# A change to a kernel

A Trainium2 kernel in Tile. Each change is traced through the code before it is run; then its result is given, and at the end why.

## The inputs

From the reference program:

~~~python
D_MODEL = 1024
BATCH = 1
SEQ = 1024
DEPTH = 1
GRID_W = 64
CTX_LEN = 256
NA_HEADS = 8
NA_DH = 64
NA_W = NA_HEADS * NA_DH
NA_KH = 8
NA_KW = 16
GDN_HEADS = 4
GDN_DK = 128
GDN_DV = 128
GDN_W = GDN_HEADS * GDN_DV
GDN_QKV_W = 2 * GDN_HEADS * GDN_DK + GDN_W
GDN_CHUNK = 64
CONV_K = 5
ROPE_AXIS_DIM = GDN_DK // 2
ROPE_BASE = 10000.0
EPS = 1e-6
MIX_W = NA_W + GDN_W
IN_WIDTHS = (NA_W, NA_W, NA_W, NA_W, GDN_QKV_W, GDN_W, 2 * GDN_HEADS, 2 * GDN_HEADS)
IN_DIM = sum(IN_WIDTHS)
IN_SPLITS = tuple(int(s) for s in np.cumsum(IN_WIDTHS)[:-1])
kernel_name = 'hybrid_natten_gdn_diffusion_block'
_drawn_inputs = setup_inputs
def setup_inputs(seed: int = 0) -> dict:
    key = jax.random.key(seed)
    ks = jax.random.split(key, 16)
    f32 = jnp.float32
    nrm = lambda kk, shape, s: jax.random.normal(kk, shape, f32) * s
    x = nrm(ks[0], (BATCH, SEQ, D_MODEL), 1.0)
    c = nrm(ks[1], (BATCH, D_MODEL), 1.0)
    ctx = nrm(ks[2], (BATCH, CTX_LEN, D_MODEL), 1.0)
    c_ctx = nrm(ks[3], (D_MODEL,), 1.0)
    w_ada = nrm(ks[4], (DEPTH, D_MODEL, 3 * D_MODEL), 0.5 * D_MODEL ** -0.5)
    b_ada = nrm(ks[5], (DEPTH, 3 * D_MODEL), 0.01)
    g_pre = 1.0 + nrm(ks[6], (DEPTH, D_MODEL), 0.02)
    g_post = 1.0 + nrm(ks[7], (DEPTH, D_MODEL), 0.02)
    w_in = nrm(ks[8], (DEPTH, D_MODEL, IN_DIM), D_MODEL ** -0.5)
    conv_w = nrm(ks[9], (DEPTH, CONV_K, GDN_QKV_W), CONV_K ** -0.5)
    rpb = nrm(ks[10], (DEPTH, NA_HEADS, 2 * NA_KH - 1, 2 * NA_KW - 1), 0.1)
    A_log = jnp.log(jax.random.uniform(ks[11], (DEPTH, 2, GDN_HEADS), f32, 1.0, 16.0))
    dt = jnp.exp(jax.random.uniform(ks[12], (DEPTH, 2, GDN_HEADS), f32,
                                    math.log(1e-3), math.log(1e-1)))
    dt_bias = dt + jnp.log(-jnp.expm1(-dt))
    gdn_norm_w = 1.0 + nrm(ks[13], (DEPTH, GDN_DV), 0.02)
    w_out = nrm(ks[14], (DEPTH, MIX_W, D_MODEL), MIX_W ** -0.5)
    return {'x': x, 'c': c, 'ctx': ctx, 'c_ctx': c_ctx, 'w_ada': w_ada, 'b_ada': b_ada,
            'g_pre': g_pre, 'g_post': g_post, 'w_in': w_in, 'conv_w': conv_w, 'rpb': rpb,
            'A_log': A_log, 'dt_bias': dt_bias, 'gdn_norm_w': gdn_norm_w, 'w_out': w_out}
def setup_inputs(seed=0):
    import zlib
    import numpy as np
    out = dict(_drawn_inputs(seed))
    spreads = {}
    factors = {'b_ada': 4.821, 'g_pre': 6.551, 'g_post': 8.0, 'rpb': 8.0, 'gdn_norm_w': 8.0}
    for name, (base, spread) in spreads.items():
        noise = np.random.default_rng([zlib.crc32(name.encode()), seed]).standard_normal(out[name].shape)
        drawn = base * np.exp(spread * noise) if base else spread * noise
        out[name] = jnp.asarray(drawn.astype(out[name].dtype))
    for name, factor in factors.items():
        out[name] = (out[name] * factor).astype(out[name].dtype)
    return out
~~~

## The kernel

This version passes the check below. Parts that the changes do not touch are left out, as marked.

~~~python
import math
from contextlib import ExitStack
import ml_dtypes
import numpy as np
import concourse.bass as bass
import concourse.tile as tile
from concourse import mybir
from concourse._compat import with_exitstack
F32 = mybir.dt.float32
F32R = mybir.dt.float32r
I32 = mybir.dt.int32
AF = mybir.ActivationFunctionType
ALU = mybir.AluOpType
AX = mybir.AxisListType
PSUM = bass.MemoryType.PSUM
DRAM = bass.MemoryType.DRAM
P = 128
D = 1024
S = 1024
CT = 256
KC = 8
EPS = 1e-6
NEG = -1.0e30
NCOLS = (24, 32, 32, 24)
KCOL0 = (0, 8, 24, 40)
GCOL0 = (8, 0, 0, 0)
CTYPE = (0, 1, 1, 2)
GW = 497
RPB_FRONT = 136
RPB_LEN = 136 + 3720 + 136
SKEW = RPB_LEN + 240
# ... lines 32 to 70 left out
MOFF = {}
# ... lines 72 to 76 left out
MTOT = _o
W_PARTS = ([((1288, 248), (4096, 16)), ((0, P), (512, P)), ((1024, 264),)]
           + [((c, P),) for c in [1536] + [P * j + o for j in range(1, 4) for o in (0, 512, 1536)]
              + [2048 + P * j for j in range(12)] + [3584 + P * j for j in range(4)]])
W_OFF = {}
# ... lines 82 to 85 left out
def by_partition(w):
    return w.reshape(KC, P, -1).transpose(1, 0, 2)
# ... lines 88 to 111 left out
def bc(ap, shape):
    return ap.to_broadcast(shape)
MERGES = "0l 0t 1l 0z 0u 1t 0w 2l 0e 1z 1u 2t 1w 3l 1e 2z 2u 3t 2w 2e 3z 3u 3w 3e"
W_ORDER = [0, 3, 1, 2, 4, 5, 6, 7]
class K:
    def __init__(self, tc, I, out, dbg=None):
        self.tc, self.nc, self.I, self.out = tc, tc.nc, I, out
        self.dbg = dbg or {}
        self.na_first = None
        self.gm = {}
        self.gate = self.last_pe = self.last_hh = None
        self.seq = False
    def order(self, r, before):
        self.tc.add_manual_dep(r.ins, before, mybir.DependencyInfo(mybir.DependencyClass.NoSync,
                               mybir.DependencyReason.DATA), reason="order on a queue")
    def mm(self, *a, **k):
        r = self.nc.tensor.matmul(*a, **k)
        if self.seq:
            self.pe(r)
    def load(self, dst, src, gate=None):
        r = self.nc.sync.dma_start(dst, src)
        self.last_load = r.ins.name
        gate = gate or self.gate
        if gate:
            self.order(r, gate)
    def dump(self, name, ap):
        if name in self.dbg:
            self.nc.sync.dma_start(self.dbg[name], ap)
    def rsqrt(self, pool, x, n, tag, eps):
        y = pool.tile([P, n], F32, name=f"rq_y_{tag}", tag=f"rq_y{n}")
        self.nc.gpsimd.tensor_scalar(y, x, eps, None, ALU.add)
        self.nc.gpsimd.tensor_tensor(y, y, bc(self.mhalf, [P, n]), ALU.pow)
        return y
    def setup(self, ctx):
        tc, nc, I = self.tc, self.nc, self.I
        self.cp = ctx.enter_context(tc.tile_pool(name="cp", bufs=1, side="left"))
        self.dp = ctx.enter_context(tc.tile_pool(name="dp", bufs=1, space=DRAM))
        cp = self.cp
        c128 = cp.tile([P, 3 * P + 2], F32, name="c128")
# ... lines 151 to 155 left out
        self.cols = cp.tile([P, 117], F32, name="cols")
        self.gg_dram = self.dp.tile([1, D], F32, name="gg_dram")
        self.nwh = cp.tile([P, 1], F32, name="nwh")
        self.ones = cp.tile([P, 1], F32, name="ones")
        nc.gpsimd.memset(self.ones, 1.0)
        self.mhalf = cp.tile([P, 1], F32, name="mhalf")
        nc.gpsimd.memset(self.mhalf, -0.5)
    def phase0(self):
        tc, nc, I = self.tc, self.nc, self.I
        cp = self.cp
        self.hh = self.hp.tile([P, KC, S], F32R, name="hh")
        self.hl = self.hp.tile([P, KC, S], F32R, name="hl")
        self.chh = self.hp.tile([P, KC, CT], F32R, name="chh")
        self.chl = self.hp.tile([P, KC, CT], F32R, name="chl")
        np_, vp, ps = self.np, self.vp, self.ps
        self.v_dram = self.dp.tile([4, 64, 4, 512], F32, name="v_dram")
        self.gates = np_.tile([P, 10, 16], F32, name="gates")
        self.vcx = np_.tile([P, 2, 512], F32, name="vcx")
        with tc.tile_pool(name="p0", bufs=1, side="right", reuse_waits="tile") as p0:
            vt = p0.tile([P, P], F32, name="vt")
            nc.sync.dma_start(vt[:117], I["vecs"])
            pv = ps.tile([P, 512], F32, name="pv", tag="ta", bufs=3)
# ... lines 178 to 181 left out
            th = p0.tile([P, 16], F32, name="th")
            sc = self.sc = self.np.tile([P, 8, 32], F32, name="sc")
# ... lines 184 to 188 left out
            ss = p0.tile([P, 4], F32, name="ss")
            raw = p0.tile([P, KC, 512], F32, name="raw")
            xt = {}
            g0, g1 = [2, 3, 4, 5], [6, 7, 8, 9]
            def chain(dst, src):
                self.load(dst, src)
                self.gate = self.last_load
            def load_x(t):
                x = p0.tile([P, D], F32, name=f"x{t}", tag="x", bufs=4)
                chain(x, I["x"][(t - 2) * P:(t - 1) * P, :])
                sq = p0.tile([P, D], F32, name=f"sq{t}", tag="sq", bufs=1)
                nc.scalar.activation(sq, x, AF.Square, accum_out=ss[:, t - 2:t - 1])
                xt[t] = x
            def norms(ts, rb, ss):
                n = len(ts)
                r = self.rsqrt(p0, ss, n, f"x{ts[0]}", D * EPS)
                rr = p0.tile([P, D], F32, name=f"rr{ts[0]}", tag="sq", bufs=1).rearrange("p (a b) -> p a b", b=P)
                nc.vector.tensor_scalar(rr[:, :n, :], bc(r[:, :n].unsqueeze(2), [P, n, P]), float(D) ** 0.5, None, ALU.mult)
                pt = ps.tile([P, 512], F32, name=f"prr{ts[0]}", tag="tb", bufs=2)
                for i in range(n):
                    nc.tensor.transpose(pt[:, i * P:(i + 1) * P], rr[:, i, :], self.ident)
                nc.scalar.copy(rb, pt[:, :n * P])
            def turn(t, k):
                tag, bufs = (("ta", 3), ("pj", 3))[k > 0]
                pt = ps.tile([P, 4, P], F32, name=f"pt{t}_{k}", tag=tag, bufs=bufs)
                for i in range(4):
                    nc.tensor.transpose(pt[:, i, :], xt[t][:, (k + i) * P:(k + i + 1) * P], self.ident)
                return pt
            def modulate(rw, hi, lo, k, w, rb, alt=True):
                m = hi.shape[-1]
                a, b = am[:, k, w:w + 1], ab[k // 2][:, 0, k % 2, w:w + 1]
                nc.vector.scalar_tensor_tensor(rw, rw, a, rb[:, :m], ALU.mult, ALU.mult)
                if k % 2 and alt:
                    nc.scalar.activation(rw, rw, AF.Identity, bias=b)
                    nc.scalar.copy(hi, rw)
                    nc.gpsimd.tensor_tensor(lo, rw, hi.bitcast(F32), ALU.subtract)
                else:
                    self.last_hh = nc.scalar.activation(hi, rw, AF.Identity, bias=b).ins.name
                    nc.vector.scalar_tensor_tensor(lo, rw, b, hi.bitcast(F32), ALU.add, ALU.subtract)
# ... lines 228 to 231 left out
            rbt = lambda nm: p0.tile([P, 512], F32, name=f"rb{nm}", tag="rb", bufs=2)
            rb = rbt("a")
            am = p0.tile([P, 8, 2], F32, name="am")
            ab = []
            wt = {c: p0.tile([P, KC, 2 * P], F32R, name=f"wqk_{c}") for c in "hl"}
            wv = ([], [])
            wqk = [tuple([w[:, k, P * i:P * i + P] for k in range(KC)] for w in wt.values()) for i in range(2)]
            at = lambda nm, tag, b: ps.tile([P, 512], F32, name=nm, tag=tag, bufs=b)
            pvs = {t: at(f"pv{t}_1", "pj" if t < 5 else "ta", 3) for t in g0}
            pqk = [at(f"p{c}0_0", "ta", 3) for c in "qk"]
            def ada(q):
                par = at(f"par{q}", "tb", 2)
                for k2 in range(0, KC, 2):
                    wa = p0.tile([P, 2, 2, 256], F32, name=f"wada{q}{k2}", tag="wada", bufs=7)
# ... lines 246 to 259 left out
                rows = p0.tile([P, 512], F32, name=f"rows{q}", tag="rows", bufs=1)
# ... lines 261 to 267 left out
                abh = p0.tile([P, 2, 2, 2], F32, name=f"ab{q}")
# ... lines 269 to 276 left out
            def products(q):
                ks = range(2 * q, 2 * q + 2)
                for t in g0:
                    self.mm_tok(pvs[t][:, :264], wv, 0, 264, self.nat_tok(t - 2), ks)
                    if t % 2:
                        yield
                for i in range(2):
                    self.mm_qk(pqk[i], wqk[i], i, 0, ks)
            def load_rows(src, nm, ss, tag, bufs):
                for i in range(src.shape[0] // P):
                    x = p0.tile([P, D], F32, name=f"xr{nm}{i}", tag=tag, bufs=bufs)
                    chain(x, src[i * P:i * P + P, :])
                    self.order(nc.scalar.activation(x, x, AF.Square, accum_out=ss[:, i:i + 1]), self.last_hh)
            def load_t(src, nm, tag, bufs, kk):
                r = []
                for k in range(0, KC, kk):
                    w = p0.tile([P, kk, D // kk], F32, name=f"xt{nm}{k}", tag=tag, bufs=bufs)
                    chain(w, src[:, k:k + kk, :])
                    r.extend(w[:, j, :] for j in range(kk))
                return r
            def gate_w(c0):
                w = [p0.tile([P, KC, P], F32, name=f"wg{c0}{c}", tag="wada", bufs=7).bitcast(F32R) for c in "hl"]
                for k in (0, 4):
                    self.load_w(self.wp, c0, P, f"gz{c0}{k}", load=chain, ks=range(k, k + 4), dst=[v[:, k:k + 4, :] for v in w])
                return [[v[:, k, :] for k in range(KC)] for v in w]
# ... lines 302 to 310 left out
            ss1, ssc = (p0.tile([P, n], F32, name=f"ss{n}_") for n in (4, 2))
# ... lines 312 to 352 left out
        self.g_dram = self.dp.tile([P, SKEW], F32, name="g_dram")
# ... lines 354 to 358 left out
    def res_gate(self, cv, ps, q):
        nc, I = self.nc, self.I
        n = 256 * q
        st = lambda nm: self.wp.tile([P, 512], F32, name=nm, tag="st", bufs=4)
        par = ps.tile([P, 512], F32, name=f"parg{q}", tag="ta", bufs=3)[:, :256]
# ... lines 364 to 372 left out
        rows = cv.tile([P, 256], F32, name=f"growg{q}", tag="grow", bufs=1)
# ... lines 374 to 378 left out
        pg = ps.tile([P, 512], F32, name=f"pg{q}", tag="ta", bufs=3)
# ... lines 380 to 383 left out
    def load_w(self, pool, c0, n, tag, bufs=(3, 4, 4), halves=2, load=None, ks=None, dst=None):
# ... lines 385 to 387 left out
        for k0 in [ks[0]] if ks else range(0, KC, kk):
            wt = lambda c, dt, nb: pool.tile([P, 528], dt, name=f"w{c}_{tag}_{k0}", tag=f"w{c}", bufs=nb)[
# ... lines 390 to 403 left out
    def mm_chan(self, ps, w, hh, hl, t0, n, perm=False, ks=range(KC)):
        nc = self.nc
        his, los = w
        for k in ks:
            wh, wl = his[k], los[k]
            xh, xl = hh[:, k, t0:t0 + n], hl[:, k, t0:t0 + n]
            if perm:
                xh, xl = (v.rearrange("p (a t c) -> p t a c", a=8, t=4) for v in (xh, xl))
            self.mm(ps, wh, xh, start=(k == 0), stop=False)
            self.mm(ps, wh, xl, start=False, stop=False)
            self.mm(ps, wl, xh, start=False, stop=(k == KC - 1))
    def mm_tok(self, ps, w, c0, n, xsel, ks=range(KC)):
        nc = self.nc
        his, los = w
        for k in ks:
            wh, wl = his[k][:, c0:c0 + n], los[k][:, c0:c0 + n]
            xh, xl = xsel(k)
            self.mm(ps, xh, wh, start=(k == 0), stop=False)
            self.mm(ps, xl, wh, start=False, stop=False)
            self.mm(ps, xh, wl, start=False, stop=(k == KC - 1))
    def nat_tok(self, t):
        return lambda k: (self.hh[:, k, t * P:(t + 1) * P], self.hl[:, k, t * P:(t + 1) * P])
    def ctx_tok(self, t):
        return lambda k: (self.chh[:, k, t * P:(t + 1) * P], self.chl[:, k, t * P:(t + 1) * P])
    def values(self, pool, w, n, tiles):
        for t in tiles:
            sel = self.nat_tok(t - 2) if t >= 2 else self.ctx_tok(t)
            pv = self.ps.tile([P, 512], F32, name=f"pv{t}_{n}", tag="pj", bufs=3)
            self.mm_tok(pv[:, :264], w, 0, 264, sel)
            self.values_out(t, n, pv)
    def values_out(self, t, n, pv):
        nc = self.nc
        m = 264 if n == 0 else 248
        if t >= 2:
            vt = self.wp.tile([P, 512], F32, name=f"vt{t}_{n}", tag="st", bufs=4)
# ... lines 439 to 446 left out
    def mm_qk(self, ps, w, i, gr, ks=range(KC)):
        if gr == 2:
            self.mm_chan(ps[:, :CT], w, self.chh, self.chl, 0, CT, ks=ks)
        elif i:
            self.mm_chan(ps, w, self.hh, self.hl, 512 * gr, 512, ks=ks)
        else:
            self.mm_chan(ps.rearrange("p (t a c) -> p t a c", t=4, a=8), w, self.hh, self.hl, 512 * gr, 512, perm=True,
                         ks=ks)
    def qk_out(self, p, i, gr, src):
# ... lines 456 to 458 left out
        hi, lo = (self.wp.tile([P, 512], F32R, name=f"s{c}_{'qk'[i]}{p}{gr}", tag="st", bufs=4)[:, :n] for c in "hl")
# ... lines 460 to 467 left out
    def na_proj(self, ap, ps, pairs):
        for p in pairs:
            for i in range(2):
                w = self.load_w(self.wp, 512 * i + P * p, P, f"n{'qk'[i]}{p}")
                for gr in (2, 0, 1)[1 - i:]:
                    pq = ps.tile([P, 512], F32, name=f"p{'qk'[i]}{p}_{gr}", tag="pj", bufs=3)
                    self.mm_qk(pq, w, i, gr)
                    self.qk_out(p, i, gr, pq)
                    yield
            yield from self.gate_proj(ap, ps, p, 1536 + P * p)
    def gate_proj(self, ap, ps, j, c0, w=None):
        nc = self.nc
        w = w or self.load_w(self.wp, c0, P, f"gz{j}")
        for gr in range(2):
            pz = ps.tile([P, 512], F32, name=f"pz{j}_{gr}", tag="pj", bufs=3)
            self.mm_chan(pz, w, self.hh, self.hl, 512 * gr, 512)
            z = self.wp.tile([P, 512], F32, name=f"st_z{j}{gr}", tag="st", bufs=4)
            nc.scalar.activation(z, pz, AF.Tanh, scale=0.5)
            nc.vector.scalar_tensor_tensor(z, z, 1.0, pz, ALU.add, ALU.mult)
            nc.sync.dma_start(self.z_dram[P * j:P * j + P, 512 * gr:512 * gr + 512], z)
            yield
    def na_load(self, na, p):
# ... lines 490 to 493 left out
        for hh in range(2):
            r0 = P * p + 64 * hh
            kk = na.tile([P, S + CT], F32, name=f"kk{p}_{hh}", tag=f"kk{hh}")
# ... lines 497 to 499 left out
            for i, c in enumerate("hl"):
                q = na.tile([P, S], F32, name=f"q{c}{p}_{hh}", tag=f"q{c}{hh}")
# ... lines 502 to 507 left out
        for hh in range(2):
            gt = na.tile([P, GW], F32, name=f"gt{p}_{hh}", tag=f"gt{hh}")
# ... lines 510 to 512 left out
        vv = na.tile([P, 2 * S], F32, name=f"vv{p}", tag="vv").rearrange("p (t n d) -> p t n d", t=4, n=4)
# ... lines 514 to 518 left out
    def pe(self, r):
        if self.last_pe:
            self.order(r, self.last_pe)
        self.last_pe = r.ins.name
    def na_attn(self, na, ps):
        nc = self.nc
        def load(p):
            qk, gts, vv = self.na_pairs.pop(p) if p in self.na_pairs else self.na_load(na, p)
            self.na_first = self.na_first or self.last_load
            self.na_last = self.last_load
            return qk, gts, vv
        def load_z(p, rt):
            zs[p, rt] = na.tile([P, 512], F32, name=f"zs{p}_{rt}", tag=f"zs{rt}", bufs=1)
            self.load(zs[p, rt], self.z_dram[P * p:P * p + P, 512 * rt:512 * rt + 512])
        self.gms, self.gmi = [self.nw.tile([P, 640], F32, name=f"gm{i}") for i in range(3)], 0
# ... lines 534 to 541 left out
        def values(j):
            p, rt, ct = units[j]
            if ct == 0:
                po[p, rt] = ps.tile([P, 4, P], F32, name=f"po{p}_{rt}", tag="po", bufs=1)
# ... lines 546 to 549 left out
            rs = self.nw.tile([P, 8], F32, name=f"rs{p}_{rt}", tag="rs", bufs=2)
            nc.vector.tensor_scalar(rs, sums[p, rt].rearrange("p a b -> p (a b)"), 2.0, None, ALU.mult)
            nc.vector.reciprocal(rs, rs)
            rb[j] = self.nw.tile([P, 640], F32, name=f"rb{p}_{rt}", tag="pt", bufs=3)[:, :512].rearrange(
                "p (a b) -> p a b", a=8)
            nc.gpsimd.tensor_copy(rb[j], bc(rs.unsqueeze(2), [P, 8, 64]))
        def end(j):
            p, rt, _ = units[j]
            pt = ps.tile([P, 512], F32, name=f"prt{p}_{rt}", tag="po", bufs=1)
# ... lines 559 to 569 left out
            if p == 2:
                self.clock += 4
                w = [self.pf.tile([P, n], F32, name=f"early_{t}", tag=t)[:, :D]
# ... lines 573 to 578 left out
        for i in range(2 * len(units) + 3):
            if i < 2 * len(units):
                j, hh = divmod(i, 2)
                p, rt, ct = units[j]
                if (ct, hh) == (0, 0):
                    sums[p, rt] = self.nw.tile([P, 4, 2], F32, name=f"sums{p}_{rt}", tag="sums", bufs=2)
# ... lines 585 to 598 left out
    def split_w(self, k, hi, lo):
        self.wo[k] = (hi.bitcast(F32R), lo.bitcast(F32R))
        self.split_later(self.I["w_out"][k * P:(k + 1) * P, :], hi, lo)
    def split_later(self, src, hi, lo):
        self.pieces.extend((src[:, o:o + 512], hi[:, o:o + 512], lo[:, o:o + 512]) for o in (0, 512))
        self.load_pieces()
    def load_pieces(self):
        while self.pieces and len(self.staged) < 2:
            src, hi, lo = self.pieces.pop(0)
            self.nraw += 1
            raw = self.g3.tile([P, 512], F32, name=f"raw{self.nraw}", tag="wor", bufs=2)
            self.load(raw, src, self.na_last)
            self.staged.append((self.clock, raw, hi, lo))
    def split_piece(self, n=1, wait=0):
        nc = self.nc
        self.clock += 1
        for _ in range(n):
            if not self.staged or self.clock - self.staged[0][0] < wait:
                return
            _, raw, hi, lo = self.staged.pop(0)
            self.order(nc.scalar.copy(hi.bitcast(F32R), raw), self.last_exp)
            nc.gpsimd.tensor_tensor(lo.bitcast(F32R), raw, hi, ALU.subtract)
            self.load_pieces()
    def split_m(self, k, z, o=0):
        nc = self.nc
        if k not in self.ms:
            if k == 3:
                w = self.g3.tile([P, 18, P], F32, name=f"m{k}", tag="kq", bufs=2).rearrange("p t c -> p (t c)")
                w = w[:, :D], w[:, D:2 * D]
            else:
                w = [self.g3.tile([P, 10, P], F32, name=f"m{c}{k}", tag="kt", bufs=2).rearrange("p t c -> p (t c)")[:, :D]
# ... lines 630 to 634 left out
    def na_scores(self, ps, p, rt, ct, hh, pair, sums):
# ... lines 636 to 650 left out
        sc = ps.tile([P, 1024], F32, name=f"sc{p}_{u}_{hh}", tag="sc", bufs=1)
# ... lines 652 to 659 left out
        nm = self.nw.tile([P, 1], F32, name=f"nm{p}_{u}_{hh}", tag="nm", bufs=4)
        pt = self.nw.tile([P, 640], F32, name=f"pt{p}_{u}_{hh}", tag="pt", bufs=3)
# ... lines 662 to 665 left out
    def na_turn(self, ps, nm, m, pt):
        nc = self.nc
        pc = ps.tile([P, 256], F32, name=f"tc{nm}", tag="tc", bufs=1)
        pl = ps.tile([P, 384], F32, name=f"tr{nm}", tag="tr", bufs=1)
        for cc in range(2):
            self.pe(nc.tensor.transpose(pc[:, cc * P:(cc + 1) * P], pt[:, 384 + cc * P:384 + (cc + 1) * P], self.ident))
        tcx = self.nw.tile([P, 2, P], F32, name=f"tcx{nm}", tag="tcx", bufs=3)
# ... lines 673 to 676 left out
        tl = self.nw.tile([P, 384], F32, name=f"tl{nm}", tag="tl", bufs=3)
        nc.scalar.copy(tl[:m, :], pl[:m, :])
        return tl, tcx
    def na_values(self, p, rt, ct, vv, turned, po):
        nc = self.nc
        m = 4 * NCOLS[ct]
        for cc in range(2):
            for hh in (1, 0):
                hb = 64 * hh
                self.pe(nc.tensor.matmul(po[hb:hb + 64, ct, :], self.vcx[:, cc, P * p + hb:P * p + hb + 64],
                                         turned[hh][1][:, cc, :], start=(cc == 0), stop=False, tile_position=(0, hb)))
        for rc in range(3):
            for hh in (1, 0):
                hb = 64 * hh
                self.pe(nc.tensor.matmul(po[hb:hb + 64, ct, :], vv[:m, ct, rt + rc, hb:hb + 64],
                                         turned[hh][0][:m, rc * P:(rc + 1) * P],
                                         start=False, stop=(rc == 2), tile_position=(0, hb)))
    def phase2(self):
        tc, nc, I = self.tc, self.nc, self.I
        ps = self.ps
        with tc.tile_pool(name="cv", bufs=1, side="right", reuse_waits="tile") as cv:
            self.yd = {}
            rope = cv.tile([P, 1536], F32, name="rope")
            nc.sync.dma_start(rope, I["rope"])
            self.ssq = self.cp.tile([P, 4, 8], F32, name="ssq")
            self.fill, self.ready = self.projections(cv), []
            kq, conv, toks = {}, {}, {}
            def step(h, c):
                if c in "QKV":
                    i = "QKV".index(c)
                    conv[c] = self.conv(cv, ps, 4 * i + h, f"{'qkv'[i]}{h}", i > 0)
                elif c == "p":
                    next(self.fill)
                elif c == "G":
                    self.gate_prep(cv, ps)
                elif c == "F":
                    self.delta_front(cv, ps, h, kq[h])
                elif c == "R":
                    self.res_gate(cv, ps, h)
                elif c == "T":
                    toks[h] = self.qk_tok(cv, ps, h, conv["Q"], conv["K"], rope)
                elif c == "B":
                    kq[h] = self.qk_back(cv, ps, h, toks[h])
                else:
                    for t0 in (0, 2, 6):
                        n = 2 if t0 == 0 else 4
                        pt = ps.tile([P, 4, P], F32, name=f"vtp{h}_{t0}", tag="tb", bufs=2)
                        for t in range(t0, t0 + n):
                            nc.tensor.transpose(pt[:, t - t0, :], conv["V"][:, self.col(t):self.col(t) + P], self.ident)
                        vs = self.wp.tile([P, 512], F32, name=f"vs{h}_{t0}", tag="st", bufs=4).rearrange("p (t c) -> p t c", t=4)
                        nc.scalar.activation(vs[:, :n, :], pt[:, :n, :], AF.Copy, scale=0.5)
                        nc.sync.dma_start(self.vt_dram[h][:, t0:t0 + n, :], vs[:, :n, :])
            blocks = iter(())
            for h in range(4):
                for c in "QK":
                    step(h, c)
                    next(blocks, None)
                for _ in blocks:
                    pass
                step(h - 1, "F") if h else step(h, "G")
                if h > 1:
                    blocks = self.inv_groups((h - 2,), lambda nm, n: cv.tile([P, n], F32, name=nm, tag=nm[:2]))
                for c in "RVppTppUB":
                    step(h, c)
                    next(blocks, None)
            step(3, "F")
            for _ in blocks:
                pass
    def projections(self, pool):
        for h in range(1, 4):
            yield from self.gate_proj(pool, self.ps, 4 + h, 3584 + P * h)
        yield from self.na_proj(pool, self.ps, [1])
        w = self.load_w(self.wp, [(1024, 264)], 264, "nv0", halves=4)
        for t in range(2, 12, 2):
            self.values(pool, w, 0, [t % 10, t % 10 + 1])
            yield
        self.ready.append(True)
        yield from self.na_proj(pool, self.ps, [2, 3])
    def conv(self, cv, ps, chunk, tag, has_ctx):
        nc = self.nc
        w = self.load_w(self.wp, 2048 + P * chunk, P, f"g{tag}")
        xp = cv.tile([P, 1286], F32, name=f"xp_{tag}", tag="xp", bufs=2)
        acc = cv.tile([P, 1282], F32, name=f"acc_{tag}", tag="acc", bufs=3)
        s0 = 0 if has_ctx else 258
        if has_ctx:
            nc.gpsimd.memset(xp[:, 0:2], 0.0)
        nc.gpsimd.memset(xp[:, 258:260], 0.0)
        nc.gpsimd.memset(xp[:, 1284:1286], 0.0)
        if has_ctx:
            pc = ps.tile([P, 512], F32, name=f"gpc_{tag}", tag="pj", bufs=3)
            self.mm_chan(pc[:, :CT], w, self.chh, self.chl, 0, CT)
            nc.scalar.copy(xp[:, 2:258], pc[:, :CT])
        for gr in range(2):
            pl = ps.tile([P, 512], F32, name=f"gpl_{tag}{gr}", tag="pj", bufs=3)
            self.mm_chan(pl, w, self.hh, self.hl, 512 * gr, 512)
            nc.scalar.copy(xp[:, 260 + 512 * gr:772 + 512 * gr], pl)
        wc = lambda tap: self.cols[:, 48 + 12 * tap + chunk:49 + 12 * tap + chunk]
        av = acc[:, s0:]
        nc.scalar.activation(av, xp[:, s0 + 2:1284], AF.Copy, scale=wc(2))
        for tap in (0, 1, 3, 4):
            nc.vector.scalar_tensor_tensor(av, xp[:, s0 + tap:s0 + tap + 1282 - s0], wc(tap), av, ALU.mult, ALU.add)
        nc.scalar.activation(xp[:, s0:1282], av, AF.Tanh, scale=0.5)
        nc.vector.scalar_tensor_tensor(av, xp[:, s0:1282], 1.0, av, ALU.add, ALU.mult)
        return acc
    @staticmethod
    def col(t):
        return t * P if t < 2 else t * P + 2
    def qk_tok(self, cv, ps, h, qa, ka, rope):
        nc, col = self.nc, self.col
        toks = []
        for which, acc in ((1, qa), (0, ka)):
            groups = ((2, 4), (6, 4)) if which else ((0, 2), (2, 4), (6, 4))
            first, m = groups[0][0], 10 - 2 * which
            ss = self.ssq[:, h, :] if which else cv.tile([P, m], F32, name=f"ss{h}", tag="ss", bufs=2)
            pts = []
            for t0, n in groups:
                pt = ps.tile([P, 4, P], F32, name=f"tp{h}_{which}_{t0}", tag="ta", bufs=3)
                for t in range(t0, t0 + n):
                    nc.tensor.transpose(pt[:, t - t0, :], acc[:, col(t):col(t) + P], self.ident)
                tok = cv.tile([P, 4, P], F32, name=f"tok{h}_{which}_{t0}", tag="tok", bufs=6)
                if which:
                    nc.scalar.copy(tok, pt)
                for t in range(n):
                    sq = cv.tile([P, P], F32, name=f"sq{h}_{which}{t0 + t}", tag="sq", bufs=1)
# ... lines 801 to 804 left out
            for t0, n, pt, tok in pts:
# ... lines 806 to 808 left out
                if t0:
                    rot = cv.tile([P, 4, P], F32, name=f"rot{h}_{which}{t0}", tag="sr", bufs=2)
# ... lines 811 to 820 left out
    def qk_back(self, cv, ps, h, toks):
        nc = self.nc
        kq = cv.tile([P, 18, P], F32, name=f"kq{h}", tag="kq", bufs=1)
        for which, t0, n, tok in toks[2:] + toks[:2]:
            pb = ps.tile([P, 4, P], F32, name=f"tb{h}_{which}_{t0}", tag="tb", bufs=2)
# ... lines 826 to 833 left out
    def gate_prep(self, vp, ps):
        tc, nc, I = self.tc, self.nc, self.I
        gt = self.gates
        T = lambda nm, pool=vp: pool.tile([P, 4, 2, 10], F32, name=nm)
        cp = self.cp
        gv = lambda lo: gt[:, :, lo:lo + 8].rearrange("p t (d h) -> p h d t", d=2)
        sm = vp.tile([P, 2, 4, 2], F32, name="sm")
# ... lines 841 to 865 left out
        ea = vp.tile([P, 4, 2], F32, name="ea")
        nc.scalar.activation(ea, sm[:, 0], AF.Exp)
        nc.vector.scalar_tensor_tensor(v8(g), v8(y), -1.0, b8(ea), ALU.mult, ALU.mult)
        pg = ps.tile([P, 512], F32, name="pgc", tag="ta", bufs=3)
# ... lines 870 to 882 left out
        pgt = ps.tile([P, 512], F32, name="pgt", tag="ta", bufs=3)
        nc.tensor.transpose(pgt[:80, :P], fl(gc), self.ident)
        gct = vp.tile([P, P], F32, name="gct", tag="sq")[:80]
        nc.vector.tensor_copy(gct, pgt[:80, :P])
        self.gc_dram = self.dp.tile([80, P], F32, name="gc_dram")
        nc.sync.dma_start(self.gc_dram, gct)
    def delta_front(self, g3, ps, h, kq):
        nc = self.nc
        gcd = self.gc_dram[:, :]
        for t0 in range(0, 10, 2):
            em = g3.tile([P, 2, 2, P], F32, name=f"em{h}_{t0}", tag="em", bufs=5)
# ... lines 894 to 900 left out
            pk = ps.tile([P, 2, 2, P], F32, name=f"pk{h}_{t0}", tag="ta", bufs=3)
# ... lines 902 to 907 left out
            pm = g3.tile([P, 2, 2, P], F32, name=f"pm{h}_{t0}", tag="pm", bufs=2)
            qe = g3.tile([P, 2, 2, P], F32, name=f"qe{h}_{t0}", tag="qe", bufs=2) if t0 else None
# ... lines 910 to 924 left out
    def inv_load(self, g, ab):
        nc = self.nc
        n = min(120, 320 - 120 * g)
        nc.sync.dma_start(ab[:n], self.ab_dram[120 * g:120 * g + n])
        ab = ab[:n].rearrange("p (a b) -> p a b", a=32)
        return ab
    def inv_groups(self, gs, tile):
        abs_ = [self.inv_load(g, tile(f"ab{g}", S)) for g in gs]
        vbs = [tile(f"vb{g}", S) for g in gs]
        tb = tile(f"tb{gs[0]}", 256 * len(gs))
        yield
        yield from self.inv_blocks(gs, abs_, vbs, [tb[:, 256 * i:256 * i + 256] for i in range(len(gs))])
    def inv_blocks(self, gs, abs_, vbs, tbs):
# ... lines 938 to 955 left out
        for g, vb in zip(gs, vbs):
            self.yd[g] = self.dp.tile([vb.shape[0], 32, 32], F32, name=f"yd{g}")
            nc.sync.dma_start(self.yd[g], vb)
    def inv_merge(self, g3, ps, h):
        nc = self.nc
        pm = []
        for d in range(2):
            pool, tag = (g3, f"pm{d}") if h % 2 else (self.pf, f"kk{d}")
            pm.append(pool.tile([P, 10, P], F32, name=f"pmf{h}_{d}", tag=tag))
            nc.sync.dma_start(pm[d][0:96], self.pm_dram[h][0:96, d])
        if h == 0:
            self.vls = [self.pf.tile([P, S], F32, name=f"vl{i}", tag=f"q{c}") for i, c in enumerate(("l0", "h1"))]
            self.tms = [g3.tile([P, 10, P], F32, name=f"tm{i}") for i in range(3)]
            self.xo = g3.tile([P, 10, 64], F32, name="xo")
# ... lines 970 to 975 left out
        vd, ld = (g3.tile([P, 2, 10, 32], F32, name=f"{c}d{h}", tag=f"{c}d", bufs=2) for c in "vl")
# ... lines 977 to 979 left out
        vx = self.pf.tile([P, S], F32, name=f"vx{h}", tag="ql1")
# ... lines 981 to 989 left out
        zt = g3.tile([P, 2, 10, 32], F32, name=f"zt{h}", tag="zt", bufs=1)
        for d in range(2):
            pz = ps.tile([P, 10, 32], F32, name=f"tz{h}_{d}", tag="ta", bufs=3)
# ... lines 993 to 1006 left out
        for d in range(2):
            pu = ps.tile([P, 10, 32], F32, name=f"tu{h}_{d}", tag="tb", bufs=2)
# ... lines 1009 to 1020 left out
        z2 = g3.tile([P, 2, 10, 64], F32, name=f"z2{h}", tag="z2", bufs=1)
        A, B = slice(0, 64), slice(64, 128)
        parts = [(d, t0, 5) for d in range(2) for t0 in (0, 5)]
        for d, t0, n in parts:
            pz = ps.tile([P, 8, 64], F32, name=f"tz2{h}_{d}{t0}", tag="ta", bufs=3)
# ... lines 1026 to 1030 left out
        for t0 in (0, 5):
            pus = [ps.tile([P, 8, 64], F32, name=f"tu2{h}_{d}{t0}", tag="tb", bufs=2) for d in range(2)]
# ... lines 1033 to 1042 left out
    def delta_load(self, g3, h):
        nc = self.nc
        tl = lambda nm, n, b: g3.tile([P, n, P], F32, name=f"{nm}{h}", tag=nm, bufs=b)
# ... lines 1046 to 1053 left out
        if h == 0:
            self.rho = self.rsqrt(self.cp, self.ssq.rearrange("p h t -> p (h t)"), 32, "rho", 4 * EPS)
            self.rho2 = self.cp.tile([P, 32], F32, name="rho2")
            nc.gpsimd.tensor_tensor(self.rho2, self.rho, self.rho, ALU.mult)
        return kq, v, kt_, *(w.rearrange("p (d t) c -> p d t c", d=2) for w in (tm, qe))
    def delta_scan(self, g3, ps):
# ... lines 1060 to 1063 left out
        for h in range(4):
            ops, st, seen = nxt, [None, None], set()
            o = g3.tile([P, 8, P], F32, name=f"o{h}", tag="o", bufs=2)
            self.ovar = g3.tile([P, 8], F32, name=f"ovar{h}", tag="ovar", bufs=2)
            chain = [ps.tile([P, 512], F32, name=f"pa{h}_{d}", tag=f"pa{d}", bufs=1)[:, :P] for d in range(2)]
            for i in range(10):
                if i == 3 and h < 3:
                    nxt = self.delta_load(g3, h + 1)
                if (h, i) == (3, 1):
                    w = [g3.tile([P, n, P], F32, name=f"early_{t}", tag=t, bufs=2).rearrange("p t c -> p (t c)")
# ... lines 1074 to 1082 left out
    def delta_step(self, g3, ps, h, i, ts, ops, st, chain, o, seen, ends):
# ... lines 1084 to 1089 left out
        for d, t, pa in dirs:
            if i < 9:
                kd.append(g3.tile([P, P], F32, name=f"kd{nm[d]}", tag="kdt", bufs=3))
# ... lines 1093 to 1096 left out
            if d:
                vb = g3.tile([P, P], F32, name=f"vb{nm[d]}", tag="vbt", bufs=2)
# ... lines 1099 to 1101 left out
            if i:
                self.pe(nc.tensor.matmul(pa, kq[:, t, :], st[d], start=True, stop=True))
                y.append(g3.tile([P, P], F32, name=f"y{nm[d]}", tag="yt", bufs=2))
# ... lines 1105 to 1107 left out
        def by_queries():
            for (d, t, pa), s in zip(dirs, old):
                self.pe(nc.tensor.matmul(po[:, d, 0, :], kq[:, t + 8, :], s, start=True, stop=True))
# ... lines 1111 to 1115 left out
        if i == 2:
            next(ends, None)
            po = self.po = ps.tile([P, 2, 2, P], F32, name=f"pos{h}", tag="os", bufs=1)
        for d, t, pa in dirs:
            self.pe(nc.tensor.matmul(pa, tm[:, d, t, :], y[d], start=True, stop=True))
            vn.append(g3.tile([P, P], F32, name=f"vn{nm[d]}", tag="vnt", bufs=4))
# ... lines 1122 to 1128 left out
        if i < 9:
            for d, t, pa in dirs:
                self.pe(nc.tensor.matmul(pa, kd[d], vn[d], start=True, stop=True))
                sn = g3.tile([P, P], F32, name=f"s{nm[d]}", tag=f"st{d}", bufs=3)
# ... lines 1133 to 1153 left out
    def squares(self, g3, h, o, ts):
        for t in ts:
            sq = g3.tile([P, P], F32, name=f"osq{h}_{t}", tag="osq", bufs=1)
            self.nc.scalar.activation(sq, o[:, t, :], AF.Square, accum_out=self.ovar[:, t:t + 1])
    def delta_end(self, g3, ps, h, o):
        nc = self.nc
        zg = g3.tile([P, S], F32, name=f"zg{h}", tag="zg", bufs=1)
# ... lines 1161 to 1169 left out
        for gr in range(2):
# ... lines 1171 to 1173 left out
            pt = ps.tile([P, 4, P], F32, name=f"ot{h}_{gr}", tag="os", bufs=1)
# ... lines 1175 to 1187 left out
    def phase4(self, p4, ps, last):
        nc, I = self.nc, self.I
        g3 = self.g3
        tl = lambda c, k: p4.tile([P, D], F32, name=f"{c}{k}")
        gt = lambda tag, n: g3.tile([P, n, P], F32, name=f"fin{tag}", tag=tag, bufs=2).rearrange("p t c -> p (t c)")
# ... lines 1193 to 1195 left out
        raws = self.pf.tile([P, 2 * S], F32, name="mr", tag="vv")
        raws = [raws[:, :D], raws[:, D:]] + [p4.tile([P, D], F32, name=f"mr{i}") for i in range(2)]
# ... lines 1198 to 1204 left out
        def split_in():
            for i, k in enumerate(ms):
                raw = raws[i % 4]
                mh, ml = (tl(c, k).bitcast(F32R) for c in ("mh", "ml"))
                self.order(nc.scalar.copy(mh, raw), self.last_exp)
                nc.vector.tensor_tensor(ml, raw, mh.bitcast(F32), ALU.subtract)
                self.ms[k] = (mh, ml)
                if i + 4 < len(ms):
                    load_m(i + 4)
                yield
        tags = ["sc", "sc", "tc", "tr", "po", "pa0", "pa1", "os"]
        xs = []
        def products(py, t, n, ks):
            tt, nn = slice(t * P, (t + 1) * P), slice(512 * n, 512 * n + 512)
            for k in ks:
                (mh, ml), (wh, wl) = self.ms[k], self.wo[k]
                nc.tensor.matmul(py, mh[:, tt], wh[:, nn], start=(k == W_ORDER[0]), stop=False)
                nc.tensor.matmul(py, ml[:, tt], wh[:, nn], start=False, stop=False)
                nc.tensor.matmul(py, mh[:, tt], wl[:, nn], start=False, stop=(k == W_ORDER[-1]))
        for tg in range(0, 8, 4):
            tns = [(t, n) for t in range(tg, tg + 4) for n in range(2)]
            pys = {}
            def new(tn, tag):
                t, n = tn
                if tag != "sc":
                    pys[tn] = ps.tile([P, 512], F32, name=f"py{t}_{n}", tag=tag, bufs=1)
                elif n == 0:
                    w = ps.tile([P, 1024], F32, name=f"py{t}", tag=tag, bufs=1)
                    pys[t, 0], pys[t, 1] = w[:, :512], w[:, 512:]
            rest = W_ORDER
            if tg == 0:
# ... lines 1236 to 1241 left out
                for i, k in enumerate(W_ORDER[:6]):
# ... lines 1243 to 1247 left out
                    if i == 3:
                        self.split_w(7, g3.tile([P, 8, P], F32, name="wh7", tag="o", bufs=2).rearrange(
# ... lines 1250 to 1253 left out
                ggb = g3.tile([P, D], F32, name="ggb", tag="zg", bufs=1)
                gd = self.gg_dram[:, :]
                nc.sync.dma_start(ggb, bass.AP(gd.tensor, gd.offset, [[0, P], [1, D]]))
                products(pys[tns[7]], *tns[7], W_ORDER[:6])
                for tn in tns:
                    products(pys[tn], *tn, [W_ORDER[6]])
                rest = W_ORDER[7:]
                w = g3.tile([P, 16, P], F32, name="finx", tag="qe", bufs=1).rearrange("p t c -> p (t c)")
                xs = [(w[:, D * i:D * i + D], gt("v", 10)[:, :D]) for i in range(2)]
            else:
                for tn, tag in zip(tns, tags):
                    new(tn, tag)
            for tn in tns:
                products(pys[tn], *tn, rest)
                t, n = tn
                if n:
                    self.out_tile(p4, t, [pys[t, n] for n in range(2)], ggb,
                                  *xs[t % 2])
    def out_tile(self, p4, t, py, ggb, x, y):
        nc, I = self.nc, self.I
        nc.sync.dma_start(x, I["x"][t * P:(t + 1) * P, :])
        ss = p4.tile([P, 2], F32, name=f"yss{t}", tag="yss", bufs=2)
        for n in range(2):
            nn = slice(512 * n, 512 * n + 512)
            nc.scalar.activation(y[:, nn], py[n], AF.Square, accum_out=ss[:, n:n + 1])
            nc.vector.tensor_tensor(y[:, nn], py[n], ggb[:, nn], ALU.mult)
        v = p4.tile([P, 1], F32, name=f"yv{t}", tag="yv", bufs=2)
        nc.vector.tensor_tensor(v, ss[:, 0:1], ss[:, 1:2], ALU.add)
        r = self.rsqrt(p4, v, 1, f"y{t}", D * EPS)
        for n in range(2):
            nn = slice(512 * n, 512 * n + 512)
            nc.vector.scalar_tensor_tensor(y[:, nn], y[:, nn], r, x[:, nn], ALU.mult, ALU.add)
            nc.sync.dma_start(self.out[t * P:(t + 1) * P, nn], y[:, nn])
    def phase_a2(self):
        tc, ps = self.tc, self.ps
        with tc.tile_pool(name="a2", bufs=1, side="right", reuse_waits="tile") as ap:
            ready = self.ready
            buf = lambda nm, tag, n: self.pf.tile([P, n], F32, name=f"{nm}_{tag}", tag=tag)
            def blocks():
                vv = buf("ab", "vv", 2 * S)
                yield from self.inv_groups((2,), lambda nm, n: buf("tb2", "qh0", n) if n < S else vv[:, :S] if "ab" in nm
                                           else vv[:, S:])
                self.mk = self.pf.tile([P, MTOT], mybir.dt.bfloat16, name="mk")
                self.load(self.mk, self.I["masks"])
                while len(ready) < 4:
                    yield
                self.na_pairs = {0: self.na_load(None, 0)}
                yield
            def merges():
                heads = [self.inv_merge(ap, ps, h) for h in range(4)]
                for c in MERGES.split():
                    h = int(c[0])
                    while c[1:] == "l" and (8 * h + 7) // 12 not in self.yd:
                        yield
                    next(heads[h])
                    if c[1:] == "e":
                        ready.append(h)
                    yield
            pr, gens = self.fill, (blocks(), merges())
            credit = [0.0, 0.0]
            first = True
            for _ in range(3):
                next(pr)
            for _ in pr:
                for i, (g, r) in enumerate(zip(gens, (3, 3))):
                    credit[i] += r
                    while credit[i] > 0:
                        if i:
                            with tc.high_priority(offset=200):
                                next(g, None)
                        elif first:
                            first = False
                            with tc.high_priority(offset=300):
                                next(g, None)
                        else:
                            next(g, None)
                        credit[i] -= 1
            for g in gens:
                for _ in g:
                    pass
    def phase_b(self):
        tc = self.tc
        g3 = self.g3
        self.wo, self.ms, self.pieces, self.staged, self.clock, self.nraw = {}, {}, [], [], 0, 0
        self.last_pe = None
        with tc.tile_pool(name="bs", bufs=1, space=PSUM, reuse_waits="tile") as ps:
            sc = self.delta_scan(g3, ps)
            with tc.tile_pool(name="nw", bufs=1, side="left", reuse_waits="tile") as self.nw, \
                 tc.tile_pool(name="na", bufs=1, side="right", reuse_waits="tile") as na:
                done = 0
                for i, _ in enumerate(self.na_attn(na, ps)):
                    while done < min(118, 1 + max(0, i - 2) * 117 // 127):
                        next(sc)
                        done += 1
            with tc.tile_pool(name="p4", bufs=1, side="right", reuse_waits="tile") as p4:
                self.phase4(p4, ps, sc)
    def run(self):
        tc = self.tc
        with ExitStack() as ctx:
            self.setup(ctx)
            dt = lambda nm, shape: self.dp.tile(shape, F32, name=nm)
            self.kq_dram = [dt(f"kq_dram{h}", [P, 18, P]) for h in range(4)]
            self.pm_dram = [dt(f"pm_dram{h}", [P, 2, 10, P]) for h in range(4)]
            self.kt_dram = [dt(f"kt_dram{h}", [P, 10, P]) for h in range(4)]
            self.vt_dram = [dt(f"vt_dram{h}", [P, 10, P]) for h in range(4)]
            self.tm_dram = [dt(f"tm_dram{h}", [P, 2, 10, P]) for h in range(4)]
            self.qe_dram = [dt(f"qe_dram{h}", [P, 2, 8, P]) for h in range(4)]
            self.qk_dram = self.dp.tile([2, 512, S + S + CT], F32, name="qk_dram")
            self.ab_dram = dt("ab_dram", [320, 1024])
            self.z_dram = dt("z_dram", [D, S])
            self.m_dram = dt("m_dram", [D, S])
            with tc.tile_pool(name="np", bufs=1, side="right", reuse_waits="tile") as self.np, ExitStack() as fx:
                with tc.tile_pool(name="wp", bufs=1, side="left", reuse_waits="tile") as self.wp, \
                     tc.tile_pool(name="hp", bufs=1, side="left", reuse_waits="tile") as self.hp, \
                     tc.tile_pool(name="as", bufs=1, space=PSUM, reuse_waits="tile") as self.ps:
                    with tc.tile_pool(name="vp", bufs=1, side="right", reuse_waits="tile") as self.vp:
                        self.phase0()
                    self.phase2()
                    self.pf = fx.enter_context(tc.tile_pool(name="pf", bufs=1, side="right", reuse_waits="tile"))
                    self.phase_a2()
                with tc.tile_pool(name="g3", bufs=1, side="left", reuse_waits="tile") as self.g3:
                    self.phase_b()
@with_exitstack
def hybrid_kernel(ctx, tc, I, out, dbg=None):
    K(tc, I, out, dbg).run()
def kernel(**inputs):
    import concourse.bacc as bacc
    from concourse.bass_utils import run_bass_kernel_spmd
    nc = bacc.Bacc("TRN2", target_bir_lowering=False, num_devices=1)
    arrays = layout_inputs(inputs)
    I = {k: nc.dram_tensor(f"in_{k}", v.shape, mybir.dt.from_np(v.dtype), kind="ExternalInput").ap()
         for k, v in arrays.items()}
    out = nc.dram_tensor("out_y", (S, D), F32, kind="ExternalOutput").ap()
    with tile.TileContext(nc, schedule_with_timeline_sim=True) as tc:
        hybrid_kernel(tc, I, out)
    r = run_bass_kernel_spmd(nc, [{f"in_{k}": v for k, v in arrays.items()}], core_ids=[0])
    return r.results[0]["out_y"].reshape(1, S, D)
~~~

## The check

Each version is built for the chip and then run in the instruction-level simulator with its race detector on. The run must end, and the outputs must be finite and agree with the reference within bounds. A version can fail by a data race, a semaphore race, a deadlock, NaN or inf, wrong values, a read of memory that it has not written, or a refusal by the build. The simulator fills memory that was never written with NaN and refuses most reads of bytes that still belong to an earlier tile. Tile gives a tile its slot at its first write; tiles of one tag take their slots in the order in which the code first writes them, while other ready work may be reordered; a deadlock over slots is found when the kernel is built.

## Change 1, to the kernel above

~~~diff
--- before.py
+++ after.py
@@ -736,7 +736,7 @@
                 step(h - 1, "F") if h else step(h, "G")
                 if h > 1:
                     blocks = self.inv_groups((h - 2,), lambda nm, n: cv.tile([P, n], F32, name=nm, tag=nm[:2]))
-                for c in "RVppTppUB":
+                for c in "RpTVppBU":
                     step(h, c)
                     next(blocks, None)
             step(3, "F")
@@ -1312,7 +1312,7 @@
             pr, gens = self.fill, (blocks(), merges())
             credit = [0.0, 0.0]
             first = True
-            for _ in range(3):
+            for _ in range(5):
                 next(pr)
             for _ in pr:
                 for i, (g, r) in enumerate(zip(gens, (3, 3))):
~~~

### Trace

1. The hunks.
- Hunk 1: the per-head step string in `phase2` goes from "RVppTppUB" to "RpTVppBU". `conv` for V moves after T, one "p" is dropped (four become three per head), and B moves before U. It touches cv tags xp (2), acc (3), tok (6), kq (1), PSUM tags pj (3), ta (3), tb (2), wp tags st and w*, `self.fill`, `blocks`, `self.ready`.
- Hunk 2: `phase_a2` advances `pr` five times instead of three before the interleave. It touches `self.fill`, `ready`, `self.yd`, `na_pairs`.

2. Yields of `projections`. Three `gate_proj` calls give yields 1-6. `na_proj([1])` gives q 2, k 3, gate 2: yields 7-13. The `values` loop gives 14-18 (t = 2,3 / 4,5 / 6,7 / 8,9 / 0,1). `ready.append(True)` runs in the 19th `next`. `na_proj([2, 3])` gives 19-32: p=2 is 19-25, p=3 is 26-32. Before: 16 + 3 = 19 consumed, then 13 loop trips. After: 12 + 5 = 17 consumed, then 15 trips, yields 18-32. No `next(self.fill)` runs off the end.

3. Does acc still fit three slots? Per head the writes are Q, K, V. Head 0 takes slots for Q0, K0; T reads both; V0 takes the third; U reads V0. Q1 can take Q0's slot (released by T0), K1 can take K0's (T0), V1 can take V0's (U0). Each release is traced earlier than the write that needs it. Head 3 follows the same pattern. `conv["Q"]`, `conv["K"]` are set before T and `conv["V"]` before U.

4. Tags across T, V, B, U. T makes five tok tiles of six; B consumes them, with V and two p steps between, none of which allocates tok. T's five ta tiles are made and handed on as tok inside `qk_tok`; V uses pj only, each evacuated by `nc.scalar.copy` into xp. B makes five tb tiles, U three; each U tile is read by the Copy into `vs` at once. kq{h} is read by F in the next head, before B of that head, as before. `vt_dram` is read only in phase B.

5. Weights held across yields. With three p per head, head 0 stops after yield 3, holding gz6 weights for yield 4 across V0 (none: V comes after yield 1), so the held spans with a conv in them are: gz5 over T, V0; gz6 over Q1, K1, R; nq1 over T, V2; nk1 over Q3, K3; then yield 10, T, V3, yield 11. Holding one weight set across two later `load_w` calls needs enough wh/wl slots: `bufs=(3, 4, 4), halves=2` means two tiles per call per tag if the left-out lines follow `range(0, KC, kk)`. gz6 holds 2 of 4; Q1 takes the other 2; K1 takes them after Q1's matmuls, which precede it. Yield 4's matmuls come later and keep their own slots. No cycle, provided hi and lo use the 4-slot tags and the 3-slot tag is staging; lines 385-403 of `load_w` are left out. The old order paused at yields 2, 4, ..., with nk1 held from 9 to 11 across T only and none across a conv except yield 12 to 13 (gz1 held over Q3, K3, R, V3), which needs the same 2 + 2 count.

6. `blocks` in phase 2 gets 8 instead of 9 calls in the string; the `for _ in blocks` drains in the next head and after `step(3, "F")` finish it. `yd[0]`, `yd[1]` exist before phase_a2.

7. The `ready` count. `blocks` waits `while len(ready) < 4`. Before, True was present from the start, so `na_load(0)` came after three merges ended. After, the first trip follows yield 18, and True is appended in trip 2. Merges advance 3 per trip: "0e" is token 9, "1e" 15, "2e" 20, so 4 entries are reached no earlier than trip 7, with the same three heads done. "3l" needs (31)//12 = 2 in `yd`, supplied by `blocks`. The gate is unchanged in meaning.

8. Does `na_load(0)` read unwritten values? All five `values` trips (yields 14-18) are traced before trip 1's generators, so `v_dram` and `vcx` are written first. `gates`: G runs at head 0; the nv0 load is columns (1024, 264) without the (4096, 16) gate columns, and these five `values` trips never preceded G.

9. Weights nv0 (`halves=4`, four tiles, loaded at yield 14) formerly spanned U3, B3, F3 with no `load_w`; now they live wholly in phase_a2, with no other load until yield 19. PSUM in phase_a2: values use pj, merges ta and tb, so no tag is shared. The st tiles are short-lived. No pool grows.

10. Forecast. No printed line shows a race, unwritten read or slot cycle. The riskiest new access is the K conv's weight load while gz6 or nk1 weights stay held, closed by `bufs=(3, 4, 4), halves=2`. `load_w`, `qk_tok`, `qk_back`, `inv_merge`, `na_load` are partly left out. A build deadlock is the residual risk; a pass is expected.

Verdict before the run: it passes the check (chance of passing: 85 in 100).

### Result

The version passed the check. It also gave the right result on a Trainium2 chip.

## Why change 1 passed

A near version deadlocked:

~~~text
DeadlockException: Deadlock detected!
Tile wh_gv3_0_3749 (needed by I-3752, InstTensorCopy from kernel.py::396) is waiting for a slot of tag 'wh' of pool 'wp' (bufs=4); all of that tag's slots are held by wh_nv0_0_3566, wh_nv0_2_3572, wh_nv0_4_3578, wh_nv0_6_3584.
Tile wr_nq2_4_4300 (needed by I-4303, InstDMACopy from kernel.py::394) is waiting for a slot of tag 'wr' of pool 'wp' (bufs=3); all of that tag's slots are held by wr_gv3_0_3748, wr_gv3_4_3754, wr_nq2_0_4294.
If the tiles on a line above must be live at the same time, raise bufs= for their tag or give some of them another tag.
  line 1387, in kernel: with tile.TileContext(nc, schedule_with_timeline_sim=True) as tc:
~~~

From that version to this one:

~~~diff
--- before.py
+++ after.py
@@ -737,5 +737,5 @@
                 if h > 1:
                     blocks = self.inv_groups((h - 2,), lambda nm, n: cv.tile([P, n], F32, name=nm, tag=nm[:2]))
-                for c in "RppTVBppU":
+                for c in "RpTVppBU":
                     step(h, c)
                     next(blocks, None)
@@ -1313,5 +1313,5 @@
             credit = [0.0, 0.0]
             first = True
-            for _ in range(3):
+            for _ in range(5):
                 next(pr)
             for _ in pr:
~~~

The weak place is `self.load_w(self.wp, [(1024, 264)], 264, "nv0", halves=4)`. The message shows that tag 'wh' has four slots and that nv0 takes all four. They stay held until the last `values` trip (yields 14-18 of `projections`) has read them. The rule comes from the code and the message: no other `load_w` that takes 'wh' slots and whose matmuls come ahead of the remaining `values` trips may be traced between yield 14 and yield 18.

The near string "RppTVBppU" keeps four "p" per head, so head 3 takes yields 13-16. Yields 13 and 14 run before V, and nv0 is loaded at 14. V3's `conv` then loads gv3, so `wh_gv3_0` waits for a slot held by the four `wh_nv0` tiles. Their release needs yields 15-18, traced after V3. The message does not name the edge that closes the cycle, but the printed code does: those trips write `pv` tiles of tag "pj", and tiles of one tag are first written in code order, so they come after V3's `gpc` and `gpl` tiles of the same tag, whose matmuls read gv3's weights. The 'wr' line is a consequence: gv3's staged tiles cannot drain.

"RpTVppBU" has three "p" per head, so `phase2` stops at yield 12. Yields 13-17 run in `range(5)` and 18 in the first loop trip; the next load, nq2, comes in the 19th `next`. The original kernel was safe because V3 preceded all four "p" of head 3.

The trace in hindsight. Step 9 decided it: nv0's four tiles see no other load until yield 19, on the yield counts of step 2, which recount correctly.

The held spans of step 5 recount correctly: gz6 covers yields 3-4 with Q1, K1 and R1 between them; in the old order nk1 covers yields 9-11 with only T2 between, and gz1, over yields 12-13, is the only hold across a conv. Step 9 leaves T3 out of what nv0 formerly spanned (T3, U3, B3, F3); the printed lines of T make no `load_w` call, so its conclusion stands.

Step 5 had to assume which tag gets which entry of `bufs=(3, 4, 4)`, because those lines of `load_w` are left out; the message confirms 'wh' 4 and 'wr' 3 and does not show 'wl'. Steps 4, 7, 8 rested on left-out lines.

To carry over. When steps that advance a generator are reordered or recounted, number its yields and mark the span over which each weight load stays held. Check that no other load of the same tag is traced inside a span that already fills the tag's slots, where the holder's remaining reads have to come after the work that uses the new load.
